# A change to a kernel

A Trainium2 kernel in raw Bass. Each change is traced through the code before it is run; then its result is given, and at the end why.

## The inputs

From the reference program:

~~~python
D_MODEL = 1024
BATCH = 1
SEQ = 1024
DEPTH = 1
DEC_BATCH = 8
DEC_SEQ = 4
PAST_LEN = 4096
PAGE_SIZE = 128
N_Q_HEADS = 8
N_KV_HEADS = 2
Q_PER_KV = N_Q_HEADS // N_KV_HEADS
HEAD_DIM = 64
ATTN_WIDTH = N_Q_HEADS * HEAD_DIM
KV_WIDTH = N_KV_HEADS * HEAD_DIM
CMP_BLOCK = 32
CMP_STRIDE = 16
CMP_RATIO = CMP_BLOCK // CMP_STRIDE
SLC_BLOCK = 64
N_SELECT = 16
WINDOW = 512
WIN_Q_BLOCK = 128
SLC_Q_BLOCK = 64
SSM_WIDTH = D_MODEL // 2
SSM_GROUP = 16
N_SSM_GROUPS = SSM_WIDTH // SSM_GROUP
SSM_STATE = 64
DT_MIN = 1e-3
DT_MAX = 1e-1
N_BUCKETS = 32
MAX_DISTANCE = 128
D_FF = 4 * D_MODEL
IN_SPLITS = (ATTN_WIDTH,) + (KV_WIDTH,) * 6 + (3 * N_Q_HEADS, SSM_WIDTH, D_MODEL, D_MODEL)
IN_WIDTH = sum(IN_SPLITS)
RMS_EPS = 1e-6
NEG_INF = -1e30
TINY = 1e-30
kernel_name = 'nsa_s5_parallel_hybrid_step'
~~~

The reference program's inputs, by name, type and shape:

~~~text
x_prompt: float32 [1, 1024, 1024]
x_sample: float32 [8, 4, 1024]
cache_k_cmp: float32 [1, 320, 128, 2, 64]
cache_v_cmp: float32 [1, 320, 128, 2, 64]
cache_k_slc: float32 [1, 320, 128, 2, 64]
cache_v_slc: float32 [1, 320, 128, 2, 64]
cache_k_win: float32 [1, 8, 512, 2, 64]
cache_v_win: float32 [1, 8, 512, 2, 64]
state_ssm_re: float32 [1, 8, 32, 64]
state_ssm_im: float32 [1, 8, 32, 64]
page_table: int32 [8, 32]
c_prompt: float32 [1, 1024]
c_sample: float32 [8, 1024]
rel_bias: float32 [32, 8]
w_ada: float32 [1, 1024, 6144]
b_ada: float32 [1, 6144]
g_norm_mix: float32 [1, 1024]
g_norm_mlp: float32 [1, 1024]
w_in: float32 [1, 1024, 3864]
cmp_pe: float32 [1, 2, 32, 64]
cmp_w1: float32 [1, 2, 32, 64, 64]
cmp_b1: float32 [1, 2, 64]
cmp_w2: float32 [1, 2, 64, 64]
ssm_lambda_re: float32 [1, 32, 64]
ssm_lambda_im: float32 [1, 32, 64]
ssm_log_dt: float32 [1, 32]
ssm_b_re: float32 [1, 32, 64, 16]
ssm_b_im: float32 [1, 32, 64, 16]
ssm_c_re: float32 [1, 32, 16, 64]
ssm_c_im: float32 [1, 32, 16, 64]
ssm_d: float32 [1, 512]
w_glu: float32 [1, 512, 512]
w_br_attn: float32 [1, 512, 1024]
w_br_ssm: float32 [1, 512, 1024]
w_out: float32 [1, 1024, 1024]
w_ff1: float32 [1, 1024, 4096]
w_ff2: float32 [1, 4096, 1024]
g_final: float32 [1024]
~~~

## The kernel

This version passes the check below. Parts that the changes do not touch are left out, as marked.

~~~python
from contextlib import ExitStack
import numpy as np
import concourse.bass as bass
from concourse import mybir
ALU = mybir.AluOpType
ACT = mybir.ActivationFunctionType
F32 = mybir.dt.float32
F32R = mybir.dt.float32r
I32 = mybir.dt.int32
U32 = mybir.dt.uint32
AXX = mybir.AxisListType.X
P = 128
D = 1024
KD = D // P
T = 1024
TB = T // P
NSEQ, TS = 8, 4
NS = NSEQ * TS
NT = T + NS
SL = NT // 3
HQ, G, R, HD = 8, 2, 4, 64
KVW = G * HD
# ... lines 23 to 25 left out
CHK = 16
# ... lines 27 to 29 left out
SG, SI, SP = 32, 16, 64
# ... lines 31 to 46 left out
def load_wait(eng, sem, n):
    eng.wait_ge(sem, 16 * n)
# ... lines 49 to 53 left out
    def sem(name):
        taken.append(nc.alloc_semaphore(name=f"{name}_{stage}"))
        return taken[-1]
# ... lines 57 to 63 left out
        mm = pe.matmul(out[g:g + 32, :], scT[:, k, :], w[:, k, :], start=(k < 4), stop=(k >= 4), skip_group_check=True)
# ... lines 65 to 67 left out
def stage_inputs(nc, e):
    NBLK = ADA_EARLY // 4
    with ExitStack() as c:
        sb = lambda n, s, d=F32: c.enter_context(nc.sbuf_tensor(n, s, d))
        sem = stage_semaphores(nc, c, "in")
# ... lines 73 to 84 left out
        x_loaded = [sem(f"x_loaded{i}") for i in range(TB + 1)]
# ... lines 86 to 89 left out
        sums_set, squared, root, rstd_set, rows_act, rows_dve, h_turned, amp_set, modulated, samples = (sem(n) for n in (
# ... lines 91 to 251 left out
def stage_ssm(nc, e):
# ... lines 253 to 255 left out
    with ExitStack() as c:
        sb = lambda n, s, d=F32: c.enter_context(nc.sbuf_tensor(n, s, d))
        sem = stage_semaphores(nc, c, "ssm")
# ... lines 259 to 278 left out
        M = sb("M", [P, H8, E1])
# ... lines 280 to 400 left out
        def _(pe):
# ... lines 402 to 515 left out
            for b in range(4):
                if b >= 2:
                    pe.wait_ge(S["y_gelu_done"], 2 * b - 2)
                for q in range(0, 8, 2):
                    j = 4 * b + q // 2
                    outs = [bank[4 + 2 * (b % 2) + h][:, q // 2 * P:(q // 2 + 1) * P] for h in range(2)]
# ... lines 522 to 530 left out
            for b in range(4):
                outs = [[bank[h][32 * i:32 * i + NSEQ, b * 64:(b + 1) * 64] for i in range(4)] for h in range(2)]
# ... lines 533 to 828 left out
def table_steps(nc, e, sb, sem):
# ... lines 830 to 847 left out
        for kv in range(2):
            sp.dma_start(perow[:, kv, :], e.cmp_pe[0, kv].rearrange("(a s) d -> a (s d)", s=2)).then_inc(cmp_rows_loaded, 16)
            sp.dma_start(b1row[:, kv, :], e.cmp_b1[:, kv, :]).then_inc(cmp_rows_loaded, 16)
        for kv in range(2):
# ... lines 852 to 891 left out
        for kv in range(2):
# ... lines 893 to 899 left out
        for kv in range(2):
# ... lines 901 to 918 left out
        for kv in range(2):
            dve.tensor_copy(e.cbias[:, kv:kv + 1], bank[6][0:HD, kv:kv + 1]).then_inc(cmp_bias_kept, 1)
    def rows(dve):
# ... lines 922 to 936 left out
def stage_project(nc, e):
    NK, NX = len(ROWS_OF), len(ROWS_OF) + R
    with ExitStack() as c:
        sb = lambda n, s, d=F32: c.enter_context(nc.sbuf_tensor(n, s, d))
        sem = stage_semaphores(nc, c, "proj")
# ... lines 942 to 946 left out
        rows = sb("rows", [P, 2, TB + 1, KVW])
# ... lines 948 to 951 left out
        w_hi, w_split, products, kept, turned, rows_kept, values_laid, ones_set = (sem(n) for n in (
# ... lines 953 to 1053 left out
        def _(act):
# ... lines 1055 to 1057 left out
            for x in range(NX):
                for s in range(3):
# ... lines 1060 to 1070 left out
                    ins.then_inc(kept, 1)
# ... lines 1072 to 1076 left out
        def _(dve):
            def weights_lo(x):
                dve.wait_ge(w_hi, x - 1)
                dve.tensor_tensor(wlo[:, x % 2], arena[:, x % 2], whi[:, x % 2], ALU.subtract).then_inc(w_split, 1)
# ... lines 1081 to 1101 left out
def stage_compress(nc, e):
    NPG = 2 * NSEQ
    NI = NPG + 2
    PR = 4
    NCK = [PAST // CHK] * PR + [T // CHK] * 2 + [PAST // CHK] * (NPG - PR)
    NH = [2] * PR + [1] * 2 + [2] * (NPG - PR)
# ... lines 1108 to 1110 left out
    with ExitStack() as c:
        sb = lambda n, s, d=F32: c.enter_context(nc.sbuf_tensor(n, s, d))
        sem = stage_semaphores(nc, c, "cmp")
# ... lines 1114 to 1121 left out
        w1hi = sb("w1_hi", [P, 2, 8, 2, HD], F32R)
        w1lo = nc.alloc_sbuf_tensor_at("w1_lo", [P, 2, 8, 2, HD], F32R, offset=e.at_w1)
# ... lines 1124 to 1131 left out
        rows = [x.rearrange("a b (c s) g d -> (a b c) (s g d)", s=CHK) for x in (e.cache_k_cmp, e.cache_v_cmp)]
# ... lines 1133 to 1136 left out
        def _(sp):
            for i, src in ((PR, e.p_k_cmp), (PR + 1, e.p_v_cmp)):
                sp.wait_ge(regrouped, done_by(i - 2))
                sp.dma_start(raw[i % 2][0:T // CHK, 0, :], src[0, 0].rearrange("(c s) g d -> c (s g d)", s=CHK)).then_inc(prompt_rows_landed[i % 2], 16)
# ... lines 1141 to 1145 left out
        def _(pool):
            def gather(i):
                n, kv = page(i) // 2, i % 2
                if i >= 3:
                    pool.wait_ge(regrouped, done_by(i - 2))
                for half in range(2):
                    col = 2 * n + half
                    pool.indirect_dma_start(raw[i % 2][:, half, :], None, rows[kv],
                                            bass.IndirectOffsetOnAxis(ap=e.rowidx[:, col:col + 1], axis=0)).then_inc(pages_landed[i % 2], 16)
# ... lines 1155 to 1170 left out
        def _(pe):
            def second(i):
                kv, C = i % 2, NCK[i]
                pe.wait_ge(hidden_done, i + 1)
                if i >= 2:
                    pe.wait_ge(outputs_kept, i - 1)
# ... lines 1177 to 1187 left out
            def turn(i, b):
                m = min(NCK[i], P)
                y, half, sp2 = first[i] + b, b % NH[i], b // NH[i]
                if b == 0 and i == 0:
                    pe.wait_ge(e.first_regrouped, 2)
                elif b == 0:
# ... lines 1194 to 1203 left out
            for b in range(4 * NH[0]):
                turn(0, b)
            pe.wait_ge(hidden_cleared, 1)
            for i in range(NI):
                C, kv = NCK[i], i % 2
                if i < 2:
                    pe.wait_ge(w1_split, i + 1)
# ... lines 1211 to 1213 left out
                for sp in range(8):
                    if sp % 2 == 0:
                        pe.wait_ge(lo_kept, first[i] + (sp // 2 + 1) * NH[i])
                    hi, lo = (w[:, kv, sp, :, :].rearrange("p j e -> p (j e)") for w in (w1hi, w1lo))
# ... lines 1218 to 1223 left out
                    if i + 1 < NI and NH[i + 1] == 1 and sp % 2 == 1:
                        turn(i + 1, sp // 2)
                    if i + 1 < NI and NH[i + 1] == 2 and sp % 2 == 1:
# ... lines 1227 to 1231 left out
        def move(i, b, dst):
            m, half, sp2 = min(NCK[i], P), b % NH[i], b // NH[i]
# ... lines 1234 to 1237 left out
        def _(act):
            def keep_hi(i, b):
                act.wait_ge(turned, first[i] + b + 1)
                if i >= 1 and b % NH[i] == 0:
                    act.wait_ge(pairs_done, 4 * (i - 1) + b // NH[i] + 1)
                src, to = move(i, b, xhi)
                act.activation(to, src, ACT.Copy).then_inc(hi_kept, 1)
            def keep_low(i):
                C = NCK[i]
                act.wait_ge(pairs_done, 4 * (i + 1))
                if i >= 1:
                    act.wait_ge(sums_done, i)
                act.activation(low[:, 0:G * C], bank[4 + i % 2][HD:P, 0:G * C], ACT.Copy).then_inc(low_kept, 1)
            def hidden(i):
# ... lines 1252 to 1261 stand in the diff
                if i >= 2:
                    keep_low(i - 2)
                n = 4 * NH[i] if i < NI else 0
                for b in range(n):
                    keep_hi(i, b)
# ... lines 1267 to 1274 left out
        def _(dve):
            def keep_lo(i, b):
                dve.wait_ge(hi_kept, first[i] + b + 1)
                src, to = move(i, b, xlo)
                dve.tensor_tensor(to, src, move(i, b, xhi)[1], ALU.subtract).then_inc(lo_kept, 1)
            def sums(i):
                C = NCK[i]
# ... lines 1282 to 1286 left out
            def keep(i):
                n, kv, C = page(i) // 2, i % 2, NCK[i]
# ... lines 1289 to 1292 left out
                elif i == PR + 1:
                    for g in range(G):
                        ins = dve.tensor_copy(e.vcp[:, 2 * g * HD:(2 * g + 1) * HD], o[0:C, g * HD:(g + 1) * HD])
                elif kv == 0:
                    ins = dve.tensor_copy(e.kcT[:, n, :], o[:, 0:C])
                else:
# ... lines 1299 to 1315 stand in the diff
                n = 4 * NH[i] if i < NI else 0
                if i >= 3:
                    keep(i - 3)
                for b in range(n):
                    if b == 0 and i >= 2:
                        sums(i - 2)
                    keep_lo(i, b)
# ... lines 1323 to 1339 left out
def stage_prompt(nc, e):
# ... lines 1341 to 1384 left out
    with ExitStack() as c:
        sb = lambda n, s, d=F32: c.enter_context(nc.sbuf_tensor(n, s, d))
        sem = stage_semaphores(nc, c, "prompt")
# ... lines 1388 to 1399 left out
        (gates_turned, gates_kept, scores_done, dve_chain, maxima_done, exps_done, reciprocals_done, scaled, cmp_scaled, turned, turned_kept,
         values_done, outputs_kept) = (sem(n) for n in (
# ... lines 1402 to 1458 left out
        def _(pe):
# ... lines 1460 to 1507 left out
            def values(chunk):
# ... lines 1509 to 1512 left out
                if br == CMP:
# ... lines 1514 to 1519 left out
                    mm.then_inc(values_done, 1)
# ... lines 1521 to 1528 left out
                if t1 == n:
                    mm.then_inc(values_done, 1)
# ... lines 1531 to 1550 left out
        def _(pool):
# ... lines 1552 to 1561 left out
            def queries_lo(o):
# ... lines 1563 to 1565 left out
                for g in range(G):
                    if g or o:
                        pool.wait_ge(q_lo, 2 * o + g)
                    pool.tensor_tensor(qlo[lanes[g], i], e.qT[lanes[g], :, q], qst[lanes[g], i, :, g, :], ALU.subtract).then_inc(q_lo, 1)
                pool.wait_ge(q_lo, 2 * (o + 1))
            def scale(u):
# ... lines 1572 to 1575 left out
                pool.tensor_scalar(p, p, rinv[:, k:k + 1], gT[:, qb, h:h + 1], ALU.mult, ALU.mult).then_inc(scaled, 1)
# ... lines 1577 to 1580 left out
            for u in range(NU):
# ... lines 1582 to 1584 left out
                if x in (4, 6) and o + 1 < TB:
                    pool.wait_ge(scaled, scaled_after(u))
                    (queries_hi, queries_lo)[x // 2 - 2](o + 1)
        @block.scalar
        def _(act):
            def copies(u):
                n = U[u][5] // HQ if is_cmp(u) else P
                for y in range(-(-tiles[u] // 4)):
# ... lines 1593 to 1596 left out
                    if is_cmp(u):
                        if u and y == 0:
                            act.wait_ge(values_done, finished[u // PER - 1, None, CMP])
                        dst = ptc[0:n, t0:t1, :]
                    else:
                        k = u // PER * R + (u % PER - 1) // 4
                        if k >= 2 and (u % PER - 1) % 4 == 0 and y == 0:
                            act.wait_ge(values_done, finished[(k - 2) // R, (k - 2) % R // 2, U[u][2]])
# ... lines 1605 to 1607 left out
            for s in range(NU + LAG + 5):
# ... lines 1609 to 1620 left out
                if v >= PER and v % PER == 4:
                    o = v // PER - 1
                    qb = QUERY_ORDER[o]
                    act.wait_ge(values_done, finished[o, R // 2 - 1, WND])
                    act.activation(e.oT[:, :, qb * P:(qb + 1) * P], outp(o).rearrange("p (r q) -> p r q", r=R), ACT.Copy).then_inc(outputs_kept, 1)
# ... lines 1626 to 1636 left out
        def _(dve):
# ... lines 1638 to 1648 left out
            def keys_lo(br, g):
                h = slice(g * HD, (g + 1) * HD)
                dve.tensor_tensor(klo[h, br, g, :], e.kT[h, br, 0:T], kst[h, br, g, :], ALU.subtract).then_inc(k_ready, 1)
            for g in range(G):
                keys_lo(0, g)
            def maxima(u):
                qb, r, br, g, lo, n = U[u]
                dve.wait_ge(scores_done, u + 1)
                if br == CMP:
                    w = n // HQ
                    c0 = max(0, 8 * qb - 9)
                    rows = cmp_score(u).rearrange("p g (r n) -> p g r n", r=R)
                    near = rows[:, :, :, c0:w]
                    link(dve.tensor_tensor(near, near, e.bc[:, :, c0 - (8 * qb - 9):16].rearrange("p (g r) c -> p g r c", g=G), ALU.add))
                    link(dve.tensor_reduce(cmax[:, :, :], rows, AXX, ALU.max))
                    dve.tensor_tensor(rows, rows, cmax[:, :, :].unsqueeze(3).to_broadcast([P, G, R, w]), ALU.subtract).then_inc(maxima_done, 1)
# ... lines 1665 to 1693 left out
            for s in range(NU + 1):
                if s < NU:
                    maxima(s)
                if s and is_cmp(s - 1):
# ... lines 1698 to 1705 stand in the diff
    W = PAST + NS
    BLK = 64
    NBK = PAST // BLK
    GRP = 9
    KG = GRP * M
    TCMP, TWIN, TSLC = 0, 2, 7
    QW = W // 4
    NTL = TSLC + 33
    with ExitStack() as c:
        sb = lambda n, s, d=F32: c.enter_context(nc.sbuf_tensor(n, s, d))
        sem = stage_semaphores(nc, c, "decode")
        ring_own = sb("ring", [P, NR - 1, CHK, KVW])
# ... lines 1718 to 1724 stand in the diff
        kt_flat = e.qT[:, :, :].rearrange("p r t -> p (r t)")[:, 0:8 * 512]
        kt = kt_flat.rearrange("p (s x) -> p s x", s=8)
        wt_front = kt_flat.rearrange("p (t x) -> p t x", x=P)
        wt = lambda t: wt_front[:, t, :] if t < NWK else wt_end[:, t - NWK, :]
        def window_slots(t, extra):
            flat = t[:, :, :].rearrange("p b x -> p (b x)")
            parts = [flat[:, 512 * i:512 * (i + 1)] for i in range(3)] + [extra]
# ... lines 1732 to 1749 stand in the diff
        first_halves = [sem(f"first_half_landed{i}") for i in range(M)]
        partial_maxima = sem("partial_maxima")
        mx = sb("mx", [P, NBAT, 4])
        parts_sum = sb("parts_sum", [P, NBAT, 4])
# ... lines 1754 to 1757 left out
        rows = [x.rearrange("a b (c s) g d -> (a b c) (s g d)", s=CHK) for x in (e.cache_k_slc, e.cache_v_slc)]
        fine_rows = e.cache_k_slc.rearrange("a b (c s) g d -> (a b c) (s g d)", s=CHK // 2)
        NG = -(-NTL // 4)
        NGA = NG // 2
        BY_ACT = (0, 2, 3)
        @block.sync
        def _(sp):
            def window(n, slots, landed, cache):
                sp.dma_start(slots[n % M], cache[0, n].rearrange("(p j) g d -> p j (g d)", j=4)).then_inc(landed[n % M], 16)
            for n in range(M):
                window(n, kwin, window_keys_landed, e.cache_k_win)
            sp.wait_ge(keys_turned, 5 * M)
            for n in range(M, 2 * M):
# ... lines 1771 to 1779 stand in the diff
            for s in range(2):
                for m in range(M):
                    pool.indirect_dma_start(ring[m][:, s * CHK // 2:(s + 1) * CHK // 2, :].rearrange("p s x -> p (s x)"), None, fine_rows,
                                            bass.IndirectOffsetOnAxis(ap=e.rowfine[:, s * M + m:s * M + m + 1], axis=0))\
                        .then_inc((first_halves, ring_landed)[s][m], 16)
            for x in range(M, NBAT * 16):
# ... lines 1786 to 1796 stand in the diff
        def _(pe):
            def keys(b, y):
                for m in range(M):
                    z = KG * b + M * y + m
                    if y == 0:
                        load_wait(pe, window_keys_landed[m], b + 1)
                    elif b == 0 and y == 1:
                        load_wait(pe, first_halves[m], 1)
                    elif (y - 1) % 4 == 0 or (b == 0 and y == 3):
                        x = 8 * b + (y - 1) // 4 * 4 + m
                        load_wait(pe, ring_landed[x % NR], x // NR + 1)
# ... lines 1808 to 1812 left out
                    for j in range(4):
                        src = kwin[m][:, j, :] if y == 0 else ring[4 * ((y - 1) // 4) + m][:, 4 * ((y - 1) % 4) + j, :]
# ... lines 1815 to 1825 left out
            def turn(b, y):
                if y >= 4:
                    if y % 2:
                        pe.wait_ge(turned_kept_dve, NGA * b + (y - 4) // 2 + 1)
                    else:
                        pe.wait_ge(turned_kept_act, NGA * b + (y - 4) // 2 + 1)
                for t in range(4 * y, min(4 * y + 4, NTL)):
                    if t < TWIN:
                        pe.wait_ge(weights_scaled[b], 1)
                        src = Sc[b][:, t * P:(t + 1) * P]
                    elif t < TSLC:
                        pe.wait_ge(weights_scaled[b], 2)
                        a = (t - TWIN) * P
                        src = Sw[b][:, a:min(a + P, WIN + NS)]
                    else:
                        pe.wait_ge(weights_scaled[b], 3 if t < TSLC + CHK else 4)
                        a = (t - TSLC) * P
                        src = Ss[b][:, a:min(a + P, W)]
                    mm = pe.transpose(bank[y % 4][0:src.shape[1], (t % 4) * P:(t % 4 + 1) * P], src, e.ident)
                mm.then_inc(weights_turned, 1)
            for b in range(NBAT):
                if b:
                    pe.wait_ge(first_scores_kept, b)
                for m in range(M):
                    n = M * b + m
                    pe.matmul(bank[4][32 * m:32 * m + 32, 0:256], e.qbd[:, n, :], e.kcT[:, n, :], start=True, stop=True)
# ... lines 1852 to 1854 left out
                mm.then_inc(first_scores_done, 1)
# ... lines 1856 to 1863 left out
            for b in range(NBAT):
                for y in range(NG):
                    turn(b, y)
                if b:
                    pe.wait_ge(outputs_kept, b)
                pe.wait_ge(turned_kept_act, NGA * (b + 1))
                pe.wait_ge(turned_kept_dve, NGA * (b + 1))
                def add(m, v, t, k=P, first=False):
                    return pe.matmul(bank[6][32 * m:32 * m + 32, 0:P], wt(t)[0:k, 32 * m:32 * m + 32], v, start=first, stop=False,
                                     skip_group_check=True)
                for half in range(2):
                    for m in range(M):
                        add(m, e.vc[:, M * b + m, half, :], TCMP + half, first=half == 0)
                for j in range(4):
# ... lines 1878 to 1886 stand in the diff
                    for s in range(CHK):
# ... lines 1888 to 1895 stand in the diff
                    mm = add(m, e.vnew[:, 0, :], TSLC + 32, NS)
                mm.then_inc(values_done, 1)
                pe.wait_ge(rows_kept, b + 1)
                pe.transpose(bank[6][:, 0:P], orow[:, :], e.ident).then_inc(rows_turned, 1)
        def copy_turned(copy, b, y):
            ins = None
            t0, t1 = 4 * y, min(4 * y + 4, NTL)
            for lo, hi, k in ((t0, min(t1, TWIN + 4), P), (TWIN + 4, TWIN + 5, NS), (max(t0, TWIN + 5), min(t1, TSLC + 32), P), (TSLC + 32, TSLC + 33, NS)):
# ... lines 1904 to 1908 left out
        def _(act):
# ... lines 1910 to 1912 left out
            def part(b, i):
                act.wait_ge(maxima_done[b], 3)
                s = Ss[b][:, i * QW:(i + 1) * QW]
                act.activation(s, s, ACT.Exp, bias=st[:, b, 2:3], accum_out=parts_sum[:, b, i:i + 1]).then_inc(exps_done[b], 1)
            def keep_turned(b):
                for y in range(0, NG, 2):
                    act.wait_ge(weights_turned, NG * b + y + 1)
                    copy_turned(lambda d, s: act.activation(d, s, ACT.Copy), b, y).then_inc(turned_kept_act, 1)
            for b in range(NBAT):
# ... lines 1922 to 1939 left out
            act.wait_ge(values_done, 1)
            keep_turned(1)
            act.wait_ge(weights_turned, NBAT * NG)
# ... lines 1943 to 1945 left out
        def _(dve):
# ... lines 1947 to 1962 left out
            def first_scores(b):
                dve.wait_ge(first_scores_done, b + 1)
# ... lines 1965 to 1980 left out
            def evac(b, y):
# ... lines 1982 to 1986 left out
                elif y == 1:
                    dve.tensor_copy(Ss[b][:, 0:512], src).then_inc(scores_kept, 1)
                else:
                    tt(by_block(Ss[b][:, (y - 1) * 512:y * 512]), by_block(src), block_mask(b, y), ALU.add).then_inc(scores_kept, 1)
# ... lines 1991 to 2027 left out
            def partial_max(b, i):
                dve.wait_ge(scores_kept, GRP * b + 2 * i + 3)
                dve.tensor_reduce(mx[:, b, i:i + 1], Ss[b][:, (0, 1024, 2048, 3072, W)[i]:(0, 1024, 2048, 3072, W)[i + 1]], AXX, ALU.max).then_inc(partial_maxima, 1)
# ... lines 2031 to 2042 left out
            def keep_turned(b):
                for y in range(1, NG, 2):
                    dve.wait_ge(weights_turned, NG * b + y + 1)
                    copy_turned(dve.tensor_copy, b, y).then_inc(turned_kept_dve, 1)
            def outputs(b):
                dve.wait_ge(values_done, b + 1)
# ... lines 2049 to 2055 left out
                ins.then_inc(outputs_kept, 1)
# ... lines 2057 to 2095 left out
def weight_slots(sb, sem, tag):
    return (sb("wraw" + tag, [P, NRAW, WK, P]), sb("whi" + tag, [P, NSPLIT, WK, P], F32R), sb("wlo" + tag, [P, NSPLIT, WK, P], F32R),
            [sem(f"w_loaded{i}") for i in range(NRAW)], sem("w_hi"), sem("w_split"))
def split_weights_hi(act, x, wraw, whi, w_loaded, w_hi, used):
# ... lines 2100 to 2102 left out
    act.activation(whi[:, x % NSPLIT], wraw[:, x % NRAW], ACT.Copy).then_inc(w_hi, 1)
def split_weights_lo(pool, x, wraw, whi, wlo, w_hi, w_split):
    pool.wait_ge(w_hi, x + 1)
    pool.tensor_tensor(wlo[:, x % NSPLIT], wraw[:, x % NRAW], whi[:, x % NSPLIT], ALU.subtract).then_inc(w_split, 1)
# ... lines 2107 to 2111 left out
        mm = pe.matmul(out, whi[:, kw, :], xhi(kx), start=False, stop=(i == n - 1))
# ... lines 2113 to 2116 left out
def stage_tail(nc, e):
# ... lines 2118 to 2126 left out
    M = T - TOK[2]
    rows = lambda tb: P if tb < TB else NS
    groups = ((0, 1), (2, 3, 4), (5, 6, 7, 8))
    with ExitStack() as c:
        sem = stage_semaphores(nc, c, "tail")
# ... lines 2132 to 2155 left out
        xT = place(at_hi, [P, KD, NT])
        mixT = place(at_mix, [P, KD, NT])
        nhi, nlo = (place(o, [P, KD, NT + NSH], F32R) for o in (at_lo, at_mix))
        yrow = place(at_mix, [P, TB + 1, D])
        grow = place(at_mix + (TB + 1) * D * 4, [P, D])
        junk = place(at_mix + (TB + 2) * D * 4, [P, 4, 512])
        ssum = place(at_mix + (TB + 4) * D * 4, [P, 3, TB + 1])
# ... lines 2163 to 2172 stand in the diff
        bank = e.bank
        win = e.w_in[0].rearrange("(k p) n -> p k n", p=P)
        w1 = e.w_ff1[0].rearrange("(k p) n -> p k n", p=P)
        w2 = e.w_ff2[0].rearrange("(k p) n -> p k n", p=P)
# ... lines 2177 to 2183 left out
        def split_done(x):
            return (w_split, x) if x else (e.first_split, 1)
        def used(x):
            if x < OUT0:
                return products, 12 * (x // 3) + (6, 9, 12)[x % 3]
            if x < MLP0:
                return outs, 3 * (x - OUT0) + 3
# ... lines 2191 to 2195 left out
        def _(sp):
            for x in range(1, NLOAD):
                if x >= 2:
                    sp.wait_ge(*split_done(x - 2))
                if x == LAST - 3:
                    sp.wait_ge(ups, NQ * NU1)
# ... lines 2202 to 2208 stand in the diff
                    a = f * P
                    if j:
                        sp.dma_start(dst[:, :, :], win[:, :, (GA0, GS0)[j - 1] + a:(GA0, GS0)[j - 1] + a + P]).then_inc(landed, 16)
# ... lines 2212 to 2216 left out
                elif x < MLP0:
# ... lines 2218 to 2228 left out
            for g in groups:
                for tb in g:
# ... lines 2231 to 2233 left out
                    sp.dma_start(out, yrow[0:rows(tb), tb, :]).then_inc(e.y_stored[tb % 3], 16)
# ... lines 2235 to 2237 left out
        def _(pe):
# ... lines 2239 to 2241 left out
            def total(v):
                f, s = v // 3, v % 3
                pe.wait_ge(squared, v + 1)
                pe.matmul(bank[5 + s][:, 0:width(s)], e.ones, sqn[:, v % 2, 0:width(s)], start=(f == 0), stop=(f == KD - 1)).then_inc(summed, 1)
            def down(x, s):
# ... lines 2247 to 2253 left out
                elif u:
                    pe.wait_ge(root, u)
                gemm(bank[4 + u % 4][:, 0:width(s)], x, ahi, alo, tok(s), every).then_inc(downs, 1)
            def turn(i):
                tb, part = turns[i]
                n = rows(tb)
# ... lines 2260 to 2262 left out
                for k in range(k0, k1):
                    mm = pe.transpose(bank[i % 4][0:n, (k - k0) * P:(k - k0 + 1) * P], xT[:, k, tb * P:tb * P + n], e.ident)
                mm.then_inc(y_turned, 1)
            for x in range(OUT0):
                f, j = x // 3, x % 3
                pe.wait_ge(*split_done(x))
                for s in range(3):
                    if j == 0:
                        for i, (_, hi, lo) in enumerate(sources):
                            n = 12 * f + 2 * s + i
                            if f == 0:
                                pe.wait_ge(o_split, n + 1)
                            if n >= 8:
                                pe.wait_ge(kept, n - 7)
                            gemm(bank[n % 8][:, 0:width(s)], x, hi, lo, tok(s), [(4 * i + k, k) for k in range(4)]).then_inc(products, 1)
                    else:
                        n = 12 * f + 3 + 3 * j + s
                        if f == 0 and j == 1:
                            pe.wait_ge(h_split, s + 1)
                        if n >= 8:
                            pe.wait_ge(kept, n - 7)
                        gemm(bank[n % 8][:, 0:width(s)], x, hhi, hlo, tok(s), every).then_inc(products, 1)
            for f in range(KD):
                pe.wait_ge(*split_done(OUT0 + f))
                for s in range(3):
                    u = 3 * f + s
                    if f == 0:
                        pe.wait_ge(m_split, 4 + s)
                    pe.wait_ge(*((kept, NM - 7 + u) if u < 5 else (added_out, u - 4)))
                    gemm(bank[u % 5][:, 0:width(s)], OUT0 + f, ahi, alo, tok(s), every).then_inc(outs, 1)
                    if u == 2:
                        pe.wait_ge(kept, NM)
                    if u >= 2:
                        total(u - 2)
            for x in range(MLP0, LAST):
                q, l = divmod(x - MLP0, FH + KD)
                pe.wait_ge(*split_done(x))
                for s in range(3):
# ... lines 2301 to 2311 left out
                    pe.wait_ge(*((added_out, 21 + u) if u < 4 else (normed, u - 3)))
# ... lines 2313 to 2334 left out
        def _(act):
            def weights_hi(x):
# ... lines 2337 to 2339 left out
                act.activation(whi[x % 2][:, :, :], wraw[x % 2][:, :, :], ACT.Copy).then_inc(w_hi, 1)
            def parts_hi(s):
                for raw, hi, _ in sources:
                    act.activation(hi[:, :, tok(s)], raw[:, :, tok(s)], ACT.Copy).then_inc(o_hi, 1)
            def keep_branches(f, s):
                for i in range(2):
                    n = 12 * f + 2 * s + i
                    act.wait_ge(products, n + 1)
                    if f:
                        act.wait_ge(mixed, 3 * (f - 1) + s + 1)
                    act.activation(brs[:, i, s, 0:width(s)], bank[n % 8][:, 0:width(s)], ACT.Copy).then_inc(kept, 1)
            def gate(f, i, s):
                n = 12 * f + 6 + 3 * i + s
                g = 6 * f + 3 * i + s
                act.wait_ge(products, n + 1)
                if g >= 3:
                    act.wait_ge(scaled, g - 2)
                act.activation(sq[:, g % 3, 0:width(s)], bank[n % 8][:, 0:width(s)], ACT.Sigmoid).then_inc(kept, 1)
            def mix_hi(s, k0, k1):
                act.activation(ahi[:, k0:k1, tok(s)], mixT[:, k0:k1, tok(s)], ACT.Copy).then_inc(m_hi, 1)
            def norm_in(v):
                f, s = v // 3, v % 3
                act.wait_ge(added_out, v + 1)
                if v >= 2:
                    act.wait_ge(summed, v - 1)
                act.activation(sqn[:, v % 2, 0:width(s)], xT[:, f, tok(s)], ACT.Square).then_inc(squared, 1)
# ... lines 2366 to 2420 left out
            for s in range(3):
                load_wait(act, h_loaded[s], 1)
                act.activation(hhi[:, :, tok(s)], mixT[:, :, tok(s)], ACT.Copy).then_inc(h_hi, 1)
            for x in range(OUT0):
                f, j = x // 3, x % 3
                for s in range(3):
                    if j == 0:
                        keep_branches(f, s)
                    else:
                        gate(f, j - 1, s)
                        if f == KD - 1 and j == 1:
                            if s == 0:
                                act.wait_ge(mixed, 3 * KD - 3)
                                act.wait_ge(products, NM - 6)
                            mix_hi(s, 0, KD - 1)
                        if f == KD - 1 and j == 2:
                            for v in ((), (0,), (1, 2))[s]:
                                act.wait_ge(mixed, 3 * KD - 2 + v)
# ... lines 2439 to 2450 left out
            for s in range(3):
                act.wait_ge(summed, 3 * KD - 2 + s)
# ... lines 2453 to 2476 left out
        def _(pool):
            for x in range(1, NLOAD):
                pool.wait_ge(w_hi, x)
                pool.tensor_tensor(wlo[x % 2][:, :, :], wraw[x % 2][:, :, :], whi[x % 2][:, :, :], ALU.subtract).then_inc(w_split, 1)
        @block.vector
        def _(dve):
            def parts_lo(s):
                for i, (raw, hi, lo) in enumerate(sources):
                    dve.wait_ge(o_hi, 2 * s + i + 1)
                    dve.tensor_tensor(lo[:, :, tok(s)], raw[:, :, tok(s)], hi[:, :, tok(s)], ALU.subtract).then_inc(o_split, 1)
            def weigh(f, i, s):
# ... lines 2488 to 2490 left out
                dve.wait_ge(kept, 12 * f + 6 + 3 * i + s + 1)
                dve.tensor_tensor(b, b, sq[:, g % 3, 0:w], ALU.mult).then_inc(scaled, 1)
                if i:
                    dve.wait_ge(scaled, g + 1)
                    dve.tensor_tensor(mixT[:, f, tok(s)], brs[:, 0, s, 0:w], b, ALU.add).then_inc(mixed, 1)
            def mix_lo(s, k0, k1, n):
                dve.wait_ge(m_hi, n)
                dve.tensor_tensor(alo[:, k0:k1, tok(s)], mixT[:, k0:k1, tok(s)], ahi[:, k0:k1, tok(s)], ALU.subtract).then_inc(m_split, 1)
            chained = [0]
            def add(done, u, b, f, s, gate_at, added):
                a, m = TOK[s], min(width(s), T - TOK[s])
                gx = e.mod[:, gate_at * KD + f, :]
                dve.wait_ge(done, u + 1)
                if s == 2 and u > 2:
                    dve.wait_ge(added, u)
                ins = dve.scalar_tensor_tensor(out=xT[:, f, a:a + m], in0=b[:, 0:m], scalar=gx[:, 0:1], in1=xT[:, f, a:a + m],
                                               op0=ALU.mult, op1=ALU.add)
                if s == 2:
                    chained[0] += 1
                    dve.tensor_tensor(by_token(tmp[:, :]), by_token(b[:, m:m + NS]), wide(gx[:, 1:NC9]), ALU.mult).then_inc(chain, 1)
                    dve.wait_ge(chain, chained[0])
                    ins = dve.tensor_tensor(xT[:, f, T:NT], xT[:, f, T:NT], tmp[:, :], ALU.add)
                ins.then_inc(added, 1)
            def norm_lo(v):
                f, s = v // 3, v % 3
                a, m = TOK[s], min(width(s), T - TOK[s])
                if s == 2:
                    dve.wait_ge(added_out, v + 1)
                    chained_samples(f)
                dve.wait_ge(n_hi, v + 3)
                ins = dve.scalar_tensor_tensor(out=nlo[:, f, NSH + a:NSH + a + m], in0=xT[:, f, a:a + m], scalar=amp[:, f, 0:1],
                                               in1=nhi[:, f, NSH + a:NSH + a + m], op0=ALU.mult, op1=ALU.subtract)
                if s == 2:
                    ins = dve.tensor_tensor(nlo[:, f, NSH + T:NSH + NT], tmp[:, :], nhi[:, f, NSH + T:NSH + NT], ALU.subtract)
                ins.then_inc(n_split, 1)
            def chained_samples(f):
                dve.tensor_tensor(by_token(tmp[:, :]), by_token(xT[:, f, T:NT]), wide(amp[:, f, 1:NC9]), ALU.mult).then_inc(scaled_samples, 1)
# ... lines 2528 to 2548 left out
            def low(u):
# ... lines 2550 to 2552 left out
                dve.tensor_tensor(alo[:, l, tok(s)], sq[:, u % 3, 0:width(s)], ahi[:, l, tok(s)], ALU.subtract).then_inc(a_split, 1)
            def keep_rows(i):
                tb, part = turns[i]
                n, (k0, k1) = rows(tb), ROWS[part]
# ... lines 2557 to 2559 left out
            def finish(g):
# ... lines 2561 to 2570 left out
                for tb in groups[g]:
                    if tb % 2 == 0:
                        n = rows(tb)
# ... lines 2574 to 2576 left out
            dve.wait_ge(o_split, 6)
            for s in range(3):
                dve.wait_ge(h_hi, s + 1)
                dve.tensor_tensor(hlo[:, :, tok(s)], mixT[:, :, tok(s)], hhi[:, :, tok(s)], ALU.subtract).then_inc(h_split, 1)
            dve.wait_ge(h_split, 3)
# ... lines 2582 to 2587 left out
                        if f == KD - 1 and i == 1:
                            mix_lo(s, KD - 1, KD, s + 4)
            dve.tensor_scalar(amp[:, :, :], e.mod[:, 4 * KD:5 * KD, :], 1.0, None, ALU.add).then_inc(amp_set, 1)
# ... lines 2591 to 2600 stand in the diff
                    dve.tensor_tensor(nlo[:, :, 0:NC9], e.mod[:, 3 * KD:4 * KD, :], nhi[:, :, 0:NC9], ALU.subtract)
                    dve.tensor_tensor(nlo[:, :, NC9:NSH], e.mod[:, 3 * KD:4 * KD, NSEQ:NC9], nhi[:, :, NC9:NSH], ALU.subtract)
                if u % 3:
                    norm_lo(u - 1)
# ... lines 2605 to 2640 left out
            for s in range(3):
                for f in (6, 7):
# ... lines 2643 to 2647 left out
                    elif f == 6:
# ... lines 2649 to 2654 left out
def stages(nc, e):
    kept = ExitStack()
    e.ossmT = kept.enter_context(nc.sbuf_tensor("ossmT", [P, SSM // P, NT], F32, side="right"))
    with nc.sbuf_tensor("hT", [P, KD, NT], F32, side="right") as hT:
        e.hT = hT
        with nc.sbuf_tensor("wu", [P, KD, SSM], F32, side="right") as wu:
            e.wu = wu
            with nc.sbuf_tensor("xT", [P, KD, NT], F32, side="right") as xT:
                e.xT = xT
# ... lines 2664 to 2669 left out
            e.hhi = nc.alloc_sbuf_tensor_at("h_hi", [P, KD, NT], F32R, offset=AT_SPLIT)
            e.w_raw = nc.alloc_sbuf_tensor_at("w_raw", [P, 2, KD, P], F32, offset=AT_SPLIT + KD * NT * 4)
            e.w_lo = nc.alloc_sbuf_tensor_at("w_lo", [P, 2, KD, P], F32R, offset=AT_SPLIT + KD * NT * 4)
            e.w_hi = nc.alloc_sbuf_tensor_at("w_hi", [P, 2, KD, P], F32R, offset=AT_SPLIT + KD * NT * 4 + 2 * KD * P * 4)
# ... lines 2674 to 2680 left out
        e.vwin = sb("vwin", [P, TB, 3 * HD])
# ... lines 2682 to 2689 left out
        e.rowidx = sb("rowidx", [P, NSEQ * 2], U32)
# ... lines 2691 to 2694 left out
        e.kcT = sb("kcT", [P, NSEQ, 256])
# ... lines 2696 to 2701 left out
        e.w1T = sb2("w1T", [P, 2, 8, 2, HD])
# ... lines 2703 to 2717 left out
def build(nc, ins, outs):
# ... lines 2719 to 2729 left out
    with ExitStack() as c:
# ... lines 2731 to 2733 left out
        sem = lambda n: c.enter_context(nc.semaphore(n))
# ... lines 2735 to 2753 left out
        e.x_keep = nc.dram_tensor("x_keep", (P, KD, NT), F32, kind="Internal").ap()
# ... lines 2755 to 2797 left out
_OUTS = [(1, T, D), (NSEQ, TS, D)] + [(1, 1, T, G, HD)] * 4 + [(1, 1, WIN, G, HD)] * 2 + [(1, 1, SG, SP)] * 2 \
    + [(1, NSEQ, TS, G, HD)] * 4 + [(1, NSEQ, WIN, G, HD)] * 2 + [(1, NSEQ, SG, SP)] * 2
def kernel(**inputs):
# ... lines 2801 to 2810 left out
    outs = [nc.dram_tensor(f"out_{i}", s, F32, kind="ExternalOutput").ap() for i, s in enumerate(_OUTS)]
# ... lines 2812 to 2814 left out
~~~

## The check

Each version is built for the chip and then run in the instruction-level simulator with its race detector on. The run must end, and the outputs must be finite and agree with the reference within bounds. A version can fail by a data race, a semaphore race, a deadlock, NaN or inf, wrong values, a read of memory that it has not written, or a refusal by the build. The simulator fills memory that was never written with NaN and refuses most reads of bytes that still belong to an earlier tile.

## Change 1, to the kernel above

~~~diff
--- before.py
+++ after.py
@@ -1252,10 +1252,8 @@
                 C = NCK[i]
                 act.wait_ge(sums_done, i + 1)
                 act.activation(hid[:, :, 0:C - 1], hid[:, :, 0:C - 1], ACT.Silu, bias=e.cbias[:, i % 2:i % 2 + 1]).then_inc(hidden_done, 1)
-            for b in range(2):
-                keep_hi(0, b)
             act.activation(w1hi[:, 0], e.w1T[:, 0], ACT.Copy).then_inc(w1_hi_set, 1)
-            for b in range(2, 4 * NH[0]):
+            for b in range(4 * NH[0]):
                 keep_hi(0, b)
             act.activation(w1hi[:, 1], e.w1T[:, 1], ACT.Copy).then_inc(w1_hi_set, 1)
             for i in range(1, NI + 1):
@@ -1299,17 +1297,15 @@
                     ins = dve.tensor_copy(e.vc[:, n, :, :], o[:, 0:2 * P].rearrange("p (h f) -> p h f", h=2))
                 ins.then_inc(outputs_kept, 1)
             dve.memset(hid[:, :, :], 0.0).then_inc(hidden_cleared, 1)
+            dve.wait_ge(w1_hi_set, 1)
+            dve.tensor_tensor(w1lo[:, 0], e.w1T[:, 0], w1hi[:, 0], ALU.subtract).then_inc(w1_split, 1)
+            for b in range(4 * NH[0]):
+                keep_lo(0, b)
             for g in range(G):
                 for r in range(R):
                     a = (g * R + r) * TS
                     dve.tensor_copy(e.qbd[g * HD:(g + 1) * HD, :, a:a + TS],
                                     e.qT[g * HD:(g + 1) * HD, r, T:NT].rearrange("p (n t) -> p n t", t=TS))
-            for b in range(2):
-                keep_lo(0, b)
-            dve.wait_ge(w1_hi_set, 1)
-            dve.tensor_tensor(w1lo[:, 0], e.w1T[:, 0], w1hi[:, 0], ALU.subtract).then_inc(w1_split, 1)
-            for b in range(2, 4 * NH[0]):
-                keep_lo(0, b)
             dve.wait_ge(w1_hi_set, 2)
             dve.tensor_tensor(w1lo[:, 1], e.w1T[:, 1], w1hi[:, 1], ALU.subtract).then_inc(w1_split, 1)
             for i in range(1, NI + 1):
@@ -1698,8 +1694,8 @@
                     cmp_weights((s - 1) // PER)
                 if s and (s - 1) % PER and (s - 1) % PER % 2 == 0:
                     reciprocals(s - 1)
-                if s in (1, 2):
-                    keys_lo(1, s - 1)
+                if s in (2, 3):
+                    keys_lo(1, s - 2)
 def stage_decode(nc, e):
     NR = 8
     NBAT, M = 2, 4
@@ -1718,7 +1714,10 @@
         spare = e.bt[:, :, :].rearrange("p h x -> p (h x)").rearrange("p (s x) -> p s x", s=CHK)
         ring = [ring_own[:, i] for i in range(NR - 1)] + [spare]
         NWK = 32
+        LATE = 3 * NR
         Ss = [sb(f"Ss{b}", [P, W]) for b in range(NBAT)]
+        ring += [Ss[0][:, i * CHK * KVW:(i + 1) * CHK * KVW].rearrange("p (s x) -> p s x", s=CHK) for i in range(2)]
+        slot = lambda x: x % NR if x < LATE else NR + x - LATE if x < LATE + 2 else x - LATE - 2
         Sw = [sb("Sw", [P, WIN + NS]), e.kT[:, 1, 256:256 + WIN + NS]]
         Sc = [sb("Sc", [P, 256]), e.kT[:, 1, 0:256]]
         wt_end = sb("wt_end", [P, NTL - NWK, P])
@@ -1732,18 +1731,20 @@
             return [x.rearrange("p (j x) -> p j x", j=4) for x in parts]
         kwin = window_slots(e.vslc, e.kT[:, 0, 0:512])
         vwin = window_slots(e.vwin, e.kT[:, 0, 512:1024])
+        compressed = e.kcT[:, :, :].rearrange("p n x -> p (n x)")
+        late_vwin = [compressed[:, 512 * i:512 * (i + 1)].rearrange("p (j x) -> p j x", j=4) for i in range(M)]
         gd = e.gd
         sc = sb("sc", [P, NBK + 1])
         scs = [sb(f"scs{b}", [P, NBK + 1]) for b in range(NBAT)]
         m8 = sb("m8", [P, 8])
         st = sb("st", [P, NBAT, 8])
-        ring_landed = [sem(f"ring_landed{i}") for i in range(NR)]
+        ring_landed = [sem(f"ring_landed{i}") for i in range(NR + 2)]
         window_keys_landed = [sem(f"window_keys_landed{i}") for i in range(M)]
         window_values_landed = [sem(f"window_values_landed{i}") for i in range(M)]
         (first_scores_done, first_scores_kept, blocks_summed, keys_turned, keys_kept_act, keys_kept_dve, scores_done, scores_kept, weights_turned,
-         turned_kept_act, turned_kept_dve, values_read, window_values_read, values_done, outputs_kept) = (sem(n) for n in (
+         turned_kept_act, turned_kept_dve, values_read, values_done, outputs_kept) = (sem(n) for n in (
             "first_scores_done", "first_scores_kept", "blocks_summed", "keys_turned", "keys_kept_act", "keys_kept_dve", "scores_done", "scores_kept",
-            "weights_turned", "turned_kept_act", "turned_kept_dve", "values_read", "window_values_read", "values_done", "outputs_kept"))
+            "weights_turned", "turned_kept_act", "turned_kept_dve", "values_read", "values_done", "outputs_kept"))
         selection_step, maxima_done, exps_done, weights_scaled = ([sem(f"{n}{b}") for b in range(NBAT)] for n in (
             "selection_step", "maxima_done", "exps_done", "weights_scaled"))
         rows_kept, rows_turned = sem("rows_kept"), sem("rows_turned")
@@ -1771,9 +1772,9 @@
                 window(n, kwin, window_keys_landed, e.cache_k_win)
             for n in range(M):
                 window(n, vwin, window_values_landed, e.cache_v_win)
+            sp.wait_ge(first_scores_done, NBAT)
             for n in range(M, 2 * M):
-                sp.wait_ge(window_values_read, n - M + 1)
-                window(n, vwin, window_values_landed, e.cache_v_win)
+                window(n, late_vwin, window_values_landed, e.cache_v_win)
         @block.gpsimd
         def _(pool):
             load_wait(pool, window_keys_landed[0], 1)
@@ -1786,11 +1787,13 @@
                 kv, b, half, m = x // 16, x // 8 % 2, x // 4 % 2, x % 4
                 if 8 <= x < 24:
                     pool.wait_ge(keys_turned, KG * ((x - 8) // 8) + M * (4 * half + 4) + m + 1)
-                elif x >= 24:
-                    pool.wait_ge(values_read, 4 * half + m + 1)
+                elif x >= LATE + 2:
+                    pool.wait_ge(values_read, x - LATE - 1)
+                elif x >= LATE:
+                    pool.wait_ge(weights_turned, NG)
                 col = 2 * (M * b + m) + half
-                pool.indirect_dma_start(ring[x % NR].rearrange("p s x -> p (s x)"), None, rows[kv],
-                                        bass.IndirectOffsetOnAxis(ap=e.rowidx[:, col:col + 1], axis=0)).then_inc(ring_landed[x % NR], 16)
+                pool.indirect_dma_start(ring[slot(x)].rearrange("p s x -> p (s x)"), None, rows[kv],
+                                        bass.IndirectOffsetOnAxis(ap=e.rowidx[:, col:col + 1], axis=0)).then_inc(ring_landed[slot(x)], 16)
             pool.wait_ge(e.first_hi_done, 1)
             pool.tensor_tensor(e.first_lo[:, :, :], e.first_raw[:, :, :], e.first_hi[:, :, :], ALU.subtract).then_inc(e.first_split, 1)
         @block.tensor
@@ -1878,9 +1881,7 @@
                     for m in range(M):
                         if j == 0:
                             load_wait(pe, window_values_landed[m], b + 1)
-                        mm = add(m, vwin[m][:, j, :], TWIN + j)
-                        if j == 3:
-                            mm.then_inc(window_values_read, 1)
+                        add(m, (vwin, late_vwin)[b][m][:, j, :], TWIN + j)
                 for m in range(M):
                     add(m, e.vnew[:, 1, :], TWIN + 4, NS)
                 for half in range(2):
@@ -1888,8 +1889,8 @@
                         for m in range(M):
                             x = 16 + 8 * b + 4 * half + m
                             if s == 0:
-                                load_wait(pe, ring_landed[x % NR], x // NR + 1)
-                            mm = add(m, ring[x % NR][:, s, :], TSLC + CHK * half + s)
+                                load_wait(pe, ring_landed[slot(x)], 1 if slot(x) >= NR else x // NR + 1)
+                            mm = add(m, ring[slot(x)][:, s, :], TSLC + CHK * half + s)
                             if s == CHK - 1:
                                 mm.then_inc(values_read, 1)
                 for m in range(M):
@@ -2163,10 +2164,11 @@
         stot = place(at_mix + (TB + 4) * D * 4 + 128, [P, 2, TB + 1])
         w_loaded = [sem(f"w_loaded{i}") for i in range(2)]
         h_loaded = [sem(f"h_loaded{i}") for i in range(3)]
-        (w_hi, w_split, o_hi, o_split, h_hi, h_split, products, kept, scaled, mixed, m_hi, m_split, x_loaded, outs, added_out, squared, summed,
+        x_loaded = [sem(f"x_loaded{i}") for i in range(4)]
+        (w_hi, w_split, o_hi, o_split, h_hi, h_split, products, kept, scaled, mixed, m_hi, m_split, outs, added_out, squared, summed,
          amp_set, n_hi, n_split, scaled_samples, root, rstd_set, ups, biases, normed, relus, squares, a_hi, a_split, downs, added_down,
          chain, gain_loaded, sums_cleared, y_turned, y_squared, y_kept, totals, y_root, y_rstd, y_done_dve, y_done_act) = (sem(n) for n in (
-            "w_hi w_split o_hi o_split h_hi h_split products kept scaled mixed m_hi m_split x_loaded outs added_out squared summed "
+            "w_hi w_split o_hi o_split h_hi h_split products kept scaled mixed m_hi m_split outs added_out squared summed "
             "amp_set n_hi n_split scaled_samples root rstd_set ups biases normed relus squares a_hi a_split downs added_down "
             "chain gain_loaded sums_cleared y_turned y_squared y_kept totals y_root y_rstd y_done_dve y_done_act").split())
         block = c.enter_context(nc.Block())
@@ -2202,7 +2204,9 @@
                     sp.dma_start(grow[:, :], e.g_final_row.unsqueeze(0).to_broadcast([P, D])).then_inc(gain_loaded, 16)
                 if x == OUT0 + 2:
                     sp.wait_ge(products, NM)
-                    sp.dma_start(xT[:, :, :], e.x_keep).then_inc(x_loaded, 16)
+                    for k in range(3):
+                        sp.dma_start(xT[:, k, :], e.x_keep[:, k, :]).then_inc(x_loaded[k], 16)
+                    sp.dma_start(xT[:, 3:KD, :], e.x_keep[:, 3:KD, :]).then_inc(x_loaded[3], 16)
                 dst, landed = wraw[x % 2], w_loaded[x % 2]
                 if x < OUT0:
                     f, j = x // 3, x % 3
@@ -2591,10 +2595,11 @@
             dve.wait_ge(amp_set, 1)
             dve.tensor_tensor(amp[:, :, :], amp[:, :, :], e.vec[:, KD:2 * KD].unsqueeze(2).to_broadcast([P, KD, NC9]), ALU.mult).then_inc(amp_set, 1)
             dve.wait_ge(amp_set, 2)
-            load_wait(dve, x_loaded, 1)
             for u in range(3 * KD):
                 if u % 3 == 0 and u:
                     norm_lo(u - 1)
+                if u % 3 == 0 and u // 3 < 4:
+                    load_wait(dve, x_loaded[u // 3], 1)
                 add(outs, u, bank[u % 5], u // 3, u % 3, 2, added_out)
                 if u == 0:
                     dve.wait_ge(n_hi, 2)
~~~

### Trace

1. The hunks, in order.
 (a) Compress ACT: `keep_hi(0, 0..1)` moves behind the `w1hi[:, 0]` copy.
 (b) Compress DVE: the `w1lo[:, 0]` subtract moves ahead of `keep_lo`, and the `e.qbd` copies move after it.
 (c) Prompt DVE: `keys_lo(1, g)` is issued at s = 2, 3 instead of 1, 2.
 (d) Decode: two ring slots are laid over `Ss[0]`, with the `slot(x)` mapping and two more `ring_landed` semaphores.
 (e) Decode: `late_vwin` is laid over `e.kcT`; `window_values_read` disappears; SP now waits on `first_scores_done`.
 (f) Decode Pool: new waits for x = 24..31.
 (g) Decode PE: values are read through `late_vwin` and `slot(x)`.
 (h) Tail: `x_loaded` becomes four semaphores, the xT load becomes four DMAs, and the DVE wait moves into the loop.

2. (a) and (b). NH[0] = 2, so 8 turns.
 - ACT: `w1hi[:, 0]` raises `w1_hi_set` to 1, then `keep_hi(0, 0..7)` waits for `turned`.
 - DVE: memset, `wait_ge(w1_hi_set, 1)`, `w1lo[:, 0]`, then `keep_lo(0, b)` waits for `hi_kept`.
 - PE issues `turn(0, 0..7)` and only afterwards waits for `hidden_cleared` and `w1_split`.
 ACT's first copy waits on none of the moved work, so no cycle forms. The w1lo overwrite still follows the ACT read through `w1_hi_set`. The printed reader of `e.qbd` is in the decode stage, so the later copies precede it as before.

3. (c). Could PE need branch 1's low keys before s = 2? The index `k = u // PER * R + (u % PER - 1) // 4`, used with `finished[(k - 2) // R, (k - 2) % R // 2, U[u][2]]`, shows groups of four units sharing one branch: units 1 to 4 are one branch and 5 to 8 the other. The earlier code supplied `keys_lo(1, 0)` only after `maxima(1)`, so unit 1, and with it its whole group, uses the other branch. Unit 5 is the first that needs branch 1. `keys_lo(1, 1)` now follows `maxima(3)`, which needs only `scores_done` 4. The increments of `k_ready` keep their order. No cycle.

4. (d) Space and mapping. CHK*KVW = 16*128 = 2048 floats; two slots take 4096 of W = 4128, so they fit inside `Ss[0]`. LATE = 24. slot(16..23) = 0..7, slot(24) = 8, slot(25) = 9, slot(26..31) = 0..5.

5. (f) Reuse of ring slots.
 - x = 26 waits `values_read` ≥ 26-24-1 = 1; slot 0 held x = 16, whose last matmul is increment 1.
 - x = 29 waits for 4; slot 3 held x = 19, increment 4.
 - x = 31 waits for 6; slot 5 held x = 21, increment 6.
 The TensorE page of the Trainium skill says matmuls complete in program order, so these counts are exact.

6. (f) `Ss[0]`. x = 24, 25 wait `weights_turned` ≥ NG. NTL = 40, so NG = 10. Each `turn(b, y)` increments once, and PE runs y = 0..9 of b = 0 first, so 10 means that every transpose reading `Ss[0]` has completed. Those transposes waited for `weights_scaled[0]` up to 4, which puts the earlier writes behind them. Pool's x = 23 waits only on `keys_turned`, and nothing in turn(0, ·) needs x ≥ 24; no deadlock.

7. (g) Ring waits. Slots 8 and 9 receive one DMA each and PE waits for 1. Slots 0..5 have landed once for x < 8, then for 8..15, 16..23 and 26..31; x // 8 + 1 = 4 for 26..31, which matches. Can two DMAs on `ring_landed[0]` be in flight together? x = 26 follows `values_read` 1, which follows PE's wait for x = 16. They cannot.

8. (e) Bytes. `kcT` holds 8*256 = 2048 floats per partition, cut into four 512-float slots. The printed reader is `pe.matmul(..., e.kcT[:, n, :], ...)` for n = 0..7, followed by `first_scores_done`; at 2 both batches have been read. The overwrite is ordered. SP's wait cannot cycle: b = 1's first scores need `first_scores_kept` 1, not these late values.

9. (e) The semaphore. SP issues `window(n, vwin, window_values_landed, e.cache_v_win)` for n = 0..3, adding 16 to `window_values_landed[0..3]`. Then it does `sp.wait_ge(first_scores_done, NBAT)`, then issues n = 4..7 into `late_vwin`, adding 16 to the same four semaphores, because `landed[n % M]` maps 4 to 0. Has n = 0 landed when n = 4 is issued?
 - The removed `sp.wait_ge(window_values_read, n - M + 1)` was raised by a PE matmul that followed `load_wait(pe, window_values_landed[m], 1)`, so it proved the landing.
 - `first_scores_done` comes after matmuls over `e.qbd` and `e.kcT`, which read no window value. PE's only printed waits on `window_values_landed` come later, after the turns.
 - Both DMAs leave from SP, but the DMA page states that completion is not FIFO per issuing engine.
 So n = 0 and n = 4 may be in flight together on one semaphore.

10. What this does to the wait. For b = 0, m = 0, PE waits for 16. Up to 32 can arrive, from two unordered DMAs. Each DMA climbs by per-engine increments, so 16 can be made from parts of both, and PE may read `vwin[0]` before it has fully landed. The Trainium skill's DMA page describes exactly this case and asks for one semaphore per in-flight slot. `late_vwin` separates the bytes but not the counts. The window keys do not share the problem: their second round follows `wait_ge(keys_turned, 5 * M)`, after PE has consumed the first round. An unseen line, such as one of PE's lines 1852 to 1863, would have to wait on window values for an order to exist; no printed line does so.

11. (h). k = 0..2 load one block each, and the fourth DMA loads blocks 3..7. DVE waits at u = 0, 3, 6, 9 for semaphores 0..3, before `add` touches block u // 3; at u ≥ 12 the fourth wait already covers blocks 4..7. `norm_lo(u - 1)` reads the preceding block. ACT's `norm_in(v)` waits for `added_out`. Each semaphore carries a single DMA. This is sound.

12. Weighing. The ring over `Ss[0]`, the `kcT` overlay and the tail split are ordered by printed lines. The fault is in `window_values_landed[m]`: PE's wait for 16 can be met by increments of either the first or the late DMA, since removing `window_values_read` took away the only order between them. A race detector works on ordering, so likely early landing of the first loads does not help. A possible data race on `vwin` follows from the same cause, but the ambiguous wait comes first. The forecast is a semaphore race.

Verdict before the run: it fails with a semaphore race (chance of passing: 9 in 100).

### Result

The version failed with a semaphore race.

~~~text
SemaphoreRace: PE (I-11307) waits for semaphore $126 window_values_landed0_decode >= 16, which can be met by SP (I-10537) (incremented it to 16) and also by SP (I-10542) (incremented it to 32): on hardware the wait may pass after either.
~~~

## Trying a fix

Steps 9 and 10 found it: I-10537 is the load of n = 0 and I-10542 the load of n = 4, both on `window_values_landed0_decode`. SP must see each first landing before its late load; waiting in the loop needs no extra semaphores and keeps `late_vwin`.

~~~diff
--- before.py
+++ after.py
@@ -1775,4 +1775,5 @@
             sp.wait_ge(first_scores_done, NBAT)
             for n in range(M, 2 * M):
+                load_wait(sp, window_values_landed[n - M], 1)
                 window(n, late_vwin, window_values_landed, e.cache_v_win)
         @block.gpsimd
~~~

Each late increment now follows the 16 that PE's first wait counts, and the count of 32 for b = 1 is unchanged. The wait cannot hang: the first loads are issued earlier by SP and need nothing from the late ones. `ring_landed` reuse is already ordered through `values_read`. The remaining risk is a fault hidden behind this one, such as a left-out reader of `e.kcT` or `Ss[0]`; a pass is likely. Chance of passing: 88 in 100.

The patched version passed the check.

The pass confirms that the added wait cures the fault; the patched version was not run on a chip. It gives up overlap between a slot's first and late loads. "SP must see each first landing" is too strong: a separate semaphore for the late round would also do. "`ring_landed` reuse is already ordered through `values_read`" holds for x = 26 to 31; x = 8 to 23 rests on `keys_turned`. No hunk was tested alone.

## Why change 1 failed

A wait for a count proves one DMA's landing only if no other DMA can supply any of that DMA's share of the count in its place. The message applies this rule, and the Trainium skill's DMA page gives the reason: completion is not FIFO per issuing engine, and two DMAs in flight can fill one count between them. Before the change, `sp.wait_ge(window_values_read, n - M + 1)` protected these lines. By the DMA page a chip could read stale `vwin` rows; on this kernel, not run.

The trace in hindsight. Step 9 decided it and holds: it asked whether n = 0 had landed when n = 4 is issued, and found that the removed wait had proved it. Step 10's doubt about the unseen PE lines 1852 to 1863 is settled: the message shows that nothing there orders the two increments. Step 3 rests partly on left-out lines, since the unit table and PE's wait for the low keys are not printed; the patched version keeps that hunk and passes. Step 12's possible data race on `vwin` has the same cause and is gone from the patched version, where the first load alone can meet PE's wait for 16.

To carry over. When a change gives a second round of DMAs its own buffer and drops the wait that held the round back, check whether the two rounds still share a completion semaphore, and whether any remaining wait proves that the first has landed.
